# A change to a kernel

A Trainium2 kernel in raw Bass. Each change is traced through the code before it is run; then its result is given, and at the end why.

## The inputs

From the reference program:

~~~python
D_MODEL = 1024
BATCH = 1
SEQ = 2048
DEPTH = 1
HEAD_DIM = 64
NSA_HEADS = 8
NSA_KV_GROUPS = 2
NSA_GROUP_SIZE = NSA_HEADS // NSA_KV_GROUPS
CMP_BLOCK = 32
CMP_STRIDE = 16
CMP_HIDDEN = 128
SEL_BLOCK = 64
SEL_TOPK = 8
WINDOW = 512
NSA_Q_BLOCK = 64
FORCED_SCORE = 1e9
DIFF_HEADS = 4
DIFF_Q_BLOCK = 128
MOE_GROUPS = 4
EXPERTS_PER_GROUP = 4
N_EXPERTS = MOE_GROUPS * EXPERTS_PER_GROUP
MOE_TOPK = 2
EXPERT_FF = D_MODEL // 8
RMS_EPS = 1e-6
SUBLN_EPS = 1e-5
NEG_INF = -1e30
N_ALIBI_HEADS = NSA_HEADS + DIFF_HEADS
NSA_Q_COLS = NSA_HEADS * HEAD_DIM
NSA_KV_COLS = NSA_KV_GROUPS * HEAD_DIM
NSA_GATE_COLS = 3 * NSA_HEADS
DIFF_QK_COLS = DIFF_HEADS * 2 * HEAD_DIM
DIFF_V_COLS = DIFF_HEADS * 2 * HEAD_DIM
IN_COLS = NSA_Q_COLS + 6 * NSA_KV_COLS + NSA_GATE_COLS + 2 * DIFF_QK_COLS + DIFF_V_COLS + 2 * D_MODEL
kernel_name = 'hybrid_nsa_diffattn_hier_moe'
_drawn_inputs = setup_inputs
def setup_inputs(seed: int = 0) -> dict:
    key = jax.random.key(seed)
    ks = jax.random.split(key, 24)
    D, L, HD = D_MODEL, DEPTH, HEAD_DIM
    def nrm(k, shape, scale):
        return jax.random.normal(k, shape, jnp.float32) * scale
    def gain(k, shape):
        return 1.0 + 0.02 * jax.random.normal(k, shape, jnp.float32)
    return {
        'x': nrm(ks[0], (BATCH, SEQ, D), 1.0),
        'norm1_g': gain(ks[1], (L, D)),
        'w_in': nrm(ks[2], (L, D, IN_COLS), D ** -0.5),
        'cmp_pe': nrm(ks[3], (L, 2, CMP_BLOCK, HD), 0.02),
        'cmp_w1': nrm(ks[4], (L, 2, CMP_BLOCK * HD, CMP_HIDDEN), (CMP_BLOCK * HD) ** -0.5),
        'cmp_b1': nrm(ks[5], (L, 2, CMP_HIDDEN), 0.02),
        'cmp_w2': nrm(ks[6], (L, 2, CMP_HIDDEN, HD), CMP_HIDDEN ** -0.5),
        'cmp_b2': nrm(ks[7], (L, 2, HD), 0.02),
        'diff_lambda': nrm(ks[8], (L, 4, HD), 0.1),
        'diff_subln_g': gain(ks[9], (L, 2 * HD)),
        'w_branch_a': nrm(ks[10], (L, NSA_HEADS * HD, D), (NSA_HEADS * HD) ** -0.5),
        'w_branch_b': nrm(ks[11], (L, DIFF_HEADS * 2 * HD, D), (DIFF_HEADS * 2 * HD) ** -0.5),
        'w_out': nrm(ks[12], (L, D, D), D ** -0.5),
        'norm2_g': gain(ks[13], (L, D)),
        'router_grp_w': nrm(ks[14], (L, D, MOE_GROUPS), D ** -0.5),
        'router_grp_b': nrm(ks[15], (L, MOE_GROUPS), 0.01),
        'router_exp_w': nrm(ks[16], (L, D, MOE_GROUPS, EXPERTS_PER_GROUP), D ** -0.5),
        'router_exp_b': nrm(ks[17], (L, MOE_GROUPS, EXPERTS_PER_GROUP), 0.01),
        'exp_w_gate': nrm(ks[18], (L, N_EXPERTS, D, EXPERT_FF), D ** -0.5),
        'exp_w_up': nrm(ks[19], (L, N_EXPERTS, D, EXPERT_FF), D ** -0.5),
        'exp_w_down': nrm(ks[20], (L, N_EXPERTS, EXPERT_FF, D), EXPERT_FF ** -0.5),
        'final_norm_g': gain(ks[21], (D,)),
    }
def setup_inputs(seed=0):
    import zlib
    import numpy as np
    out = dict(_drawn_inputs(seed))
    spreads = {}
    factors = {'cmp_pe': 22.096,
     'cmp_b1': 8.0,
     'cmp_b2': 5.906,
     'diff_subln_g': 3.529,
     'router_grp_b': 64.0,
     'router_exp_b': 21.008,
     'final_norm_g': 7.514,
     'norm2_g': 3.836}
    for name, (base, spread) in spreads.items():
        noise = np.random.default_rng([zlib.crc32(name.encode()), seed]).standard_normal(out[name].shape)
        drawn = base * np.exp(spread * noise) if base else spread * noise
        out[name] = __import__('jax').numpy.asarray(drawn.astype(out[name].dtype))
    for name, factor in factors.items():
        out[name] = (out[name] * factor).astype(out[name].dtype)
    return out
~~~

## The kernel

This version passes the check below. Parts that the changes do not touch are left out, as marked.

~~~python
from contextlib import contextmanager
import numpy as np
from concourse.alu_op_type import AluOpType
D = 1024
T = 2048
P = 128
HD = 64
DT = D // P
NT = T // P
NCH = T // 512
NSA_HEADS, GROUPS, PAIRS = 8, 2, 4
DIFF_HEADS = 4
# ... lines 13 to 16 left out
NBLK = T // SEL_BLOCK
# ... lines 18 to 26 left out
T_Q, T_KC, T_VC, T_KS, T_KW, T_DIFF, T_GATE = 0, 4, 5, 6, 7, 8, 16
# ... lines 28 to 41 left out
def norm_and_v_projection(nc, d, ident, half, xnT, sums, w, w_in, spilled, v_stored):
# ... lines 43 to 47 left out
    HALF, HK, HC, RING = NT // 2, DT // 2, VCOLS // 2, 6
    USED = (0, 2, 1, 5, 4, 6, 7)
    with ExitStack() as ctx:
        sem = ctx.enter_context(phase_semaphores(nc))
# ... lines 52 to 56 left out
        stat = ctx.enter_context(nc.sbuf_tensor("p1_stat", [P, 2, 4], fp32))
# ... lines 58 to 215 left out
            def turn(m):
                pe.wait_ge(xs_ready, m + 1)
                if m >= 1:
                    pe.wait_ge(xt_ready, 2 * m)
                for dt in range(DT):
                    mm = nc.tensor.transpose(tr[dt // 4][:, dt % 4, :], xs[:, m % 2, dt * P:(dt + 1) * P], ident[:])
                mm.then_inc(tr_ready, 1)
# ... lines 223 to 262 left out
def t_projection(nc, d, s, xnT, sums, w, w_in, spilled, v_stored):
# ... lines 264 to 268 left out
    HK, HT, QK, QT, UNITS = DT // 2, T // 2, DT // 4, 256, 8
    ROUNDS = 2 * UNITS
    NN = 7 * ROUNDS
    NC, RING = 6, 3
# ... lines 273 to 275 left out
    with ExitStack() as ctx:
        sem = ctx.enter_context(phase_semaphores(nc, [*w_in, *spilled, *v_stored]))
        sb = lambda name, shape: ctx.enter_context(nc.sbuf_tensor("p2_" + name, shape, fp32))
        w_more = sb("w_more", [P, 4, DT, P])
        outer = [sb(f"outer{k}", [P, 2, HK, P]) for k in range(3)]
        result, stored = s.result, s.stored
# ... lines 282 to 292 left out
        free = xnT[:, 0:HK, HT:T]
# ... lines 294 to 325 left out
        def wait_place(eng, n):
# ... lines 327 to 331 left out
            else:
                slot, use = final_block(u, *{0: (0, 0), 1: (1, 1), 3: (1, 0)}[i])
# ... lines 334 to 336 left out
        def _(sp):
# ... lines 338 to 359 left out
            def load_first():
                sp.wait_ge(made[2], 7 * (ROUNDS - 1))
                sp.wait_ge(made[3], 7 * (ROUNDS - 1))
                for u in (1, UNITS + 1):
                    for cols in range(2):
                        slot, use = final_block(u, 0, cols)
# ... lines 366 to 505 left out
        def _(dve):
# ... lines 507 to 525 left out
            def combine(n):
# ... lines 527 to 538 left out
                if i == 4:
                    slot, use = final_block(u, 0, 1)
# ... lines 541 to 595 left out
def load_chunk(sp, d, s, c):
    cols = slice(c * 512, (c + 1) * 512)
    sp.dma_start(s.cmp_dist[:, 4 * c:4 * c + 4, :], d["cmp_dist"][:, 4 * c:4 * c + 4, :]).then_inc(s.cmp_dist_in[c], 16)
    sp.dma_start(s.q[:, :, cols], d["qkT"][0:PAIRS, :, cols].rearrange("i p c -> p i c")).then_inc(s.q_in[c], 16)
def compress(nc, d, s, sem):
# ... lines 601 to 605 left out
    AX = mybir.AxisListType
    NJ = CMP_BLOCK // 2
    with ExitStack() as ctx:
# ... lines 609 to 614 left out
        spread = s.dist[:].rearrange("p (j h) -> p j h", h=CMP_HIDDEN)
        b1 = ctx.enter_context(nc.sbuf_tensor("c_b1", [P, 2], fp32))
        w2 = ctx.enter_context(nc.sbuf_tensor("c_w2", [P, 2, P], fp32))
        w2v = ctx.enter_context(nc.sbuf_tensor("c_w2v", [P, HD], fp32))
        b2k = ctx.enter_context(nc.sbuf_tensor("c_b2k", [P, 1], fp32))
        b2v = ctx.enter_context(nc.sbuf_tensor("c_b2v", [P, P], fp32))
        bias = ctx.enter_context(nc.sbuf_tensor("c_bias", [P, 2], fp32))
# ... lines 622 to 628 left out
        cleared = sem("c_cleared")
        w1_in = [s.w1_first_in, sem("c_w1_in1")]
        raw_in = [[s.raw_first_in, sem("c_raw_in01")], [sem("c_raw_in10"), sem("c_raw_in11")]]
        pe_in = s.pe_in
        even_ready = sem("c_even_ready")
        small_in = sem("c_small_in")
        spread_ready = sem("c_spread_ready")
        pe_w1_ready = sem("c_pe_w1_ready")
        pb_ready = sem("c_pb_ready")
        bias_ready = sem("c_bias_ready")
        ph_ready = sem("c_ph_ready")
        hid_zero = sem("c_hid_zero")
        hid_ready = sem("c_hid_ready")
        pkv_ready = sem("c_pkv_ready")
        block = ctx.enter_context(nc.Block())
        @block.sync
        def _(sp):
# ... lines 646 to 656 left out
            NC, UNITS = len(s.stored), 2 * T_GATE // 4
            for slot in range(NC):
                sp.wait_ge(s.stored[slot], 16 * len([n for n in range(4 * 2 * UNITS) if n % NC == slot]))
        @block.tensor
        def _(pe):
# ... lines 662 to 684 left out
            for g in range(GROUPS):
                mm = nc.tensor.matmul(pv[:, g * HD:(g + 1) * HD], hid[:, 2 + g, :], w2v[:], start=True, stop=True)
            mm.then_inc(pkv_ready, 1)
        @block.vector
        def _(dve):
            nc.vector.memset(hid[:, :, NCMP:P], 0.0).then_inc(hid_zero, 1)
            nc.vector.memset(s.kc[:, NCMP:P], 0.0).then_inc(cleared, 1)
            nc.vector.memset(ones[:], 1.0)
            dve.wait_ge(pe_in, 16)
            for v in range(2):
# ... lines 695 to 697 left out
                nc.vector.tensor_tensor(spread, w1[v], pe_sb[:, v, :].unsqueeze(2).to_broadcast([P, NJ, CMP_HIDDEN]),
                                        ALU.mult).then_inc(spread_ready, 1)
                dve.wait_ge(spread_ready, v + 1)
                nc.vector.tensor_reduce(pe_w1[:, v, :], spread.rearrange("p j h -> p h j"), AX.X, ALU.add).then_inc(pe_w1_ready, 1)
# ... lines 702 to 704 left out
                nc.vector.tensor_tensor(bias[:, v:v + 1], pb[:, v:v + 1], b1[:, v:v + 1], ALU.add).then_inc(bias_ready, 1)
            dve.wait_ge(pkv_ready, 1)
            dve.wait_ge(cleared, 1)
            for g in range(GROUPS):
                rows = slice(g * HD, (g + 1) * HD)
                nc.vector.tensor_scalar(s.kc[rows, 0:NCMP], pk[rows, 0:NCMP], b2k[rows, :], None, ALU.add)
            nc.vector.tensor_tensor(s.vc[:], pv[:, 0:P], b2v[:], ALU.add)
        @block.scalar
        def _(act):
            for v, g in ((0, 1), (1, 0), (1, 1)):
                load_raw(nc.scalar, d, raw[v][g], v, g, 1).then_inc(raw_in[v][g], 16)
            for v in range(2):
                for g in range(GROUPS):
                    act.wait_ge(raw_in[v][g], 32)
                    nc.scalar.activation(even[v][g], raw[v][g].rearrange("p (b r) -> p r b", r=CMP_STRIDE)[:, 0:CMP_STRIDE:2, :],
                                         ACT.Copy).then_inc(even_ready, 1)
            act.wait_ge(hid_zero, 1)
            for v in range(2):
                act.wait_ge(bias_ready, v + 1)
                for g in range(GROUPS):
                    act.wait_ge(ph_ready, 2 * v + g + 1)
                    nc.scalar.activation(hid[:, 2 * v + g, 0:NCMP], ph[2 * v + g][:, 0:NCMP], ACT.Gelu_apprx_tanh,
                                         bias=bias[:, v:v + 1]).then_inc(hid_ready, 1)
def compressed_attention(nc, d, s, sem):
    from concourse import mybir
    from contextlib import ExitStack
    fp32 = mybir.dt.float32
    ALU = mybir.AluOpType
    ACT = mybir.ActivationFunctionType
# ... lines 734 to 759 stand in the diff
        pq = [ctx.enter_context(nc.psum_tensor(f"a_pq{k}", [P, GROUPS, 4, P], fp32)) for k in range(2)]
        pt = [ctx.enter_context(nc.psum_tensor(f"a_pt{g}", [P, 4, P], fp32)) for g in range(GROUPS)]
# ... lines 762 to 771 stand in the diff
        @block.sync
        def _(sp):
            load_chunk(sp, d, s, 1)
            sp.dma_start(s.overlap[:], d["overlap"]).then_inc(s.select_in, 16)
# ... lines 776 to 815 stand in the diff
                for g in range(GROUPS):
                    mask_row(s, nc.gpsimd.tensor_tensor, 0, j, g).then_inc(s.b_first_masked, 1)
        @block.tensor
        def _(pe):
            def scores(n):
                c, i = steps[n]
                w = width(n)
                if i == 0:
                    pe.wait_ge(s.q_in[c], 16)
                if n >= 2:
                    pe.wait_ge(added, n - 1)
                for j in range(4):
                    t = (4 * c + j) * P
                    for g in range(GROUPS):
# ... lines 830 to 881 stand in the diff
                c, i = steps[n]
                act.wait_ge(neg_ready, n + 1)
# ... lines 884 to 917 stand in the diff
            def link(op):
                count[0] += 1
                op.then_inc(chain, 1)
                dve.wait_ge(chain, count[0])
            def maxima(n):
                c, i = steps[n]
                w = width(n)
                dve.wait_ge(scored, n + 1)
# ... lines 926 to 932 stand in the diff
                dve.wait_ge(added, n + 1)
                nc.vector.tensor_reduce(stat[:, n % 4, 0], x, AX.X, ALU.max).then_inc(maxed, 1)
# ... lines 935 to 948 stand in the diff
                    nc.vector.tensor_tensor(rate, total, s.cmp_valid[:, 0:4].unsqueeze(1).to_broadcast([P, GROUPS, 4]), ALU.mult).then_inc(rate_ready, 1)
                else:
                    nc.vector.reciprocal(rate, total).then_inc(rate_ready, 1)
# ... lines 952 to 973 stand in the diff
                link(op)
                for j in range(4):
                    op = nc.vector.match_replace(imp[:, g, j, :], top[:, g, j, :], imp[:, g, j, :], NEG)
                link(op)
                nc.vector.tensor_scalar(s.mask[:, g, ts, :], x, NEG, NEG, ALU.not_equal, ALU.mult).then_inc(chosen, 1)
# ... lines 979 to 990 stand in the diff
def sel_at(k):
    return 0 if k % 2 == 0 else SELW - (2 * PAIR_ORDER[k] + 2) * P
def load_queries(sp, d, s, k):
    p = PAIR_ORDER[k]
    sp.dma_start(s.b_q[k % 2][:], d["qkT"][0:PAIRS, :, p * 2 * P:(p + 1) * 2 * P].rearrange("i p c -> p i c")).then_inc(s.b_q_in[k % 2], 16)
def load_distances(sp, d, s, k):
    for j in range(2):
        n = (2 * PAIR_ORDER[k] + j + 1) * P
        for g in range(GROUPS):
            sp.dma_start(s.b_sel[:, j, g, sel_at(k):sel_at(k) + n], d["dist"][:, T - n:T]).then_inc(s.b_dist_in[k % 2], 16)
def mask_row(s, add, k, j, g):
    t = 2 * PAIR_ORDER[k] + j
    n = 2 * (t + 1)
    x = s.b_sel[:, j, g, sel_at(k):sel_at(k) + (t + 1) * P].rearrange("p (b c) -> p b c", c=SEL_BLOCK)
    return add(x, x, s.mask[:, g, t, 0:n].unsqueeze(2).to_broadcast([P, n, SEL_BLOCK]), AluOpType.add)
def chunks_of(start, count):
    return [(k, min(512, start + count - k)) for k in range(start, start + count, 512)]
# ... lines 1008 to 1016 left out
def sparse_plan():
    units = [(p, i) for p in PAIR_ORDER for i in range(PAIRS)]
    flats, segs, first, last_sel, end = [], [], [], [], []
# ... lines 1020 to 1033 left out
    NF, NS = len(flats), len(segs)
# ... lines 1035 to 1039 left out
    at = [0] * NS
    room, c = RATE, 10 ** 9
    for n in reversed(range(NS)):
# ... lines 1043 to 1050 left out
    for n in range(NS):
        u, b = segs[n][0], segs[n][1]
        free = -2 if u < 2 else ((last_sel[u - 2] if b == "S" else end[u - 2] - 2) + 1) // 2
        at[n] = max(at[n], free, at[n - 1] if n else -2)
        assert at[n] + 2 <= wanted[(u, b)], (n, segs[n], at[n], wanted[(u, b)])
    return units, flats, segs, first, last_sel, end, cycles, at
def copiers(flats, segs, cycles, seg_cycle):
# ... lines 1058 to 1069 left out
    for c in range(cycles):
        dve = max(dve - CYCLE, 0) + scaling.get(c, 0)
        act = max(act - CYCLE, 0) + exping.get(c, 0)
        for f in (2 * c, 2 * c + 1):
            if f >= len(flats):
                continue
# ... lines 1076 to 1082 left out
def sparse_attention(nc, d, s):
# ... lines 1084 to 1088 left out
    AX = mybir.AxisListType
    units, flats, segs, first, last_sel, end, cycles, seg_cycle = sparse_plan()
    NU, NF, NS = len(units), len(flats), len(segs)
    NP = len(PAIR_ORDER)
    slopes = [2.0 ** (-8.0 * (h + 1) / N_ALIBI) for h in range(NSA_HEADS)]
# ... lines 1094 to 1101 left out
    segs_of = lambda u, b: [n for n in range(NS) if segs[n][0] == u and segs[n][1] == b]
    last_seg = {(u, b): segs_of(u, b)[-1] for u in range(NU) for b in "SW"}
    rows_done = [n for n in range(NS) if n + 1 == NS or segs[n + 1][0:3] != segs[n][0:3]]
# ... lines 1105 to 1107 left out
    for n in range(NS):
# ... lines 1109 to 1112 left out
    last_unit = [PAIRS * k + PAIRS - 1 for k in range(NP)]
    final = cycles + 2
    with ExitStack() as ctx:
        sb = lambda name, shape: ctx.enter_context(nc.sbuf_tensor("b_" + name, shape, fp32))
        wdist, q, sel, q_in, dist_in = s.b_wdist, s.b_q, s.b_sel, s.b_q_in, s.b_dist_in
        prob_s = [sb(f"prob_s{k}", [P, GROUPS, T]) for k in range(4)]
        prob_w = [sb(f"prob_w{k}", [P, GROUPS, WINDOW + P]) for k in range(4)]
        probT = sb("probT", [P, 4, 512])
        scales = sb("scales", [P, 2, 512])
        part = sb("part", [P, 2, 512])
        y = sb("y", [P, 2, 2 * P])
        RING = 4
        seg_max = sb("seg_max", [P, RING, 2, 2, GROUPS, 2])
        neg = sb("neg", [P, RING, 2, 2, GROUPS])
        total = sb("total", [P, RING, 2, 2, GROUPS])
        rate = sb("rate", [P, 2, 2, 2, GROUPS, HD])
        pq = [ctx.enter_context(nc.psum_tensor(f"b_pq{g}", [P, 1024], fp32)) for g in range(GROUPS)]
        pt = [ctx.enter_context(nc.psum_tensor(f"b_pt{k}", [P, 512], fp32)) for k in range(2)]
        po = [ctx.enter_context(nc.psum_tensor(f"b_po{k}", [P, 512], fp32)) for k in range(2)]
        ya_in, stored = ([nc.alloc_semaphore(f"b_{n}{b}") for b in range(2)] for n in ("ya_in", "stored"))
        masked, scores_ready, scaled, max_ready, exp_done, inverted, rate_ready, turned, dve_copied, act_copied, \
            used, out_done, half_summed, y_ready = (nc.alloc_semaphore("b_" + n) for n in (
# ... lines 1135 to 1139 left out
        def copied(eng, f):
# ... lines 1141 to 1145 left out
        def _(sp):
# ... lines 1147 to 1151 left out
            def load_compressed(u):
                p, i = units[u]
                if u >= 2:
                    sp.wait_ge(stored[u % 2], 16 * (u // 2))
                sp.dma_start(y[:, u % 2, :], d["ycT"][i][:, p * 2 * P:(p + 1) * 2 * P]).then_inc(ya_in[u % 2], 16)
            def store(u):
                p, i = units[u]
                sp.wait_ge(y_ready, u + 1)
                sp.dma_start(d["yaT"][i][:, p * 2 * P:(p + 1) * 2 * P], y[:, u % 2, :]).then_inc(stored[u % 2], 16)
# ... lines 1161 to 1178 left out
        def _(pool):
# ... lines 1180 to 1184 left out
            def make_rates(u):
                p, i = units[u]
                gate = s.gates[:, 2 * p:2 * p + 2, :].rearrange("p t (g i b) -> p b t g i", g=GROUPS, b=3)
# ... lines 1188 to 1190 left out
                whole = [P, 2, GROUPS, HD]
# ... lines 1192 to 1194 left out
            def add_up(u):
                pool.wait_ge(out_done, u + 1)
                pool.wait_ge(ya_in[u % 2], 16 * (u // 2 + 1))
                out = y[:, u % 2, :]
                nc.gpsimd.tensor_tensor(out, out, part[:, u % 2, 0:2 * P], ALU.add).then_inc(half_summed, 1)
                pool.wait_ge(half_summed, u + 1)
                nc.gpsimd.tensor_tensor(out, out, part[:, u % 2, 2 * P:], ALU.add).then_inc(y_ready, 1)
# ... lines 1202 to 1213 left out
        def _(pe):
# ... lines 1215 to 1232 left out
            def turn(f):
                u, kind, kb, tiles = flats[f]
                p, i = units[u]
                if f >= 2:
                    copied(pe, f - 2)
                if kind in "SW" and (f == first[u] or kind != flats[f - 1][1]):
                    pe.wait_ge(exp_done, exps_of_unit[u] - (4 if kind == "S" else 0))
                if kind == "R":
                    pe.wait_ge(rate_ready, 2 * u + 2)
                    for k in range(2):
                        for j in range(2):
                            mm = nc.tensor.transpose(pt[f % 2][:, (2 * k + j) * P:(2 * k + j + 1) * P],
                                                     rate[:, u % 2, k, j].rearrange("p g e -> p (g e)"), s.ident[:])
                else:
                    for g in range(GROUPS):
                        for j in tiles:
                            lo = 0 if kind == "S" else max(0, 2 * p + j - WINDOW // P)
                            at = g * len(tiles) * P + tiles.index(j) * P
                            mm = nc.tensor.transpose(pt[f % 2][:, at:at + P],
                                                     slot(u, kind, j)[:, g, (kb - lo) * P:(kb - lo + 1) * P], s.ident[:])
                mm.then_inc(turned, 1)
            def values(f):
                u, kind, kb, tiles = flats[f]
                copied(pe, f)
                if f == first[u] and u >= 2:
                    pe.wait_ge(out_done, u - 1)
                v0 = V_SEL if kind == "S" else V_WIN
                o = (0 if kind == "S" else 2 * P) + tiles[0] * P
                w = len(tiles) * P
                for g in range(GROUPS):
                    mm = nc.tensor.matmul(po[u % 2][g * HD:(g + 1) * HD, o:o + w], s.vsw[:, kb, v0 + g * HD:v0 + (g + 1) * HD],
                                          probT[:, f % 4, g * w:(g + 1) * w],
                                          start=(f == first[u] or (kind == "W" and flats[f - 1][1] == "S")),
                                          stop=(flats[f + 1][1] != kind))
                mm.then_inc(used, 1)
# ... lines 1268 to 1277 left out
        def _(act):
            def exponential(n, g):
# ... lines 1280 to 1284 left out
                nc.scalar.activation(x, x, ACT.Exp, bias=neg[:, u % RING, k, j, g:g + 1],
                                     accum_out=total[:, u % RING, k, j, g:g + 1]).then_inc(exp_done, 1)
            def copy(f):
                u, kind, _, tiles = flats[f]
                act.wait_ge(turned, f + 1)
                if kind == "R":
                    if u >= 2:
                        act.wait_ge(out_done, u - 1)
                    nc.scalar.activation(scales[:, u % 2, :], pt[f % 2][:, :], ACT.Copy).then_inc(act_copied, 1)
                else:
                    w = GROUPS * len(tiles) * P
                    reuse = [x for x in blocks if x % 4 == f % 4 and x < f]
                    if reuse:
                        act.wait_ge(used, used_after[reuse[-1]])
                    nc.scalar.activation(probT[:, f % 4, 0:w], pt[f % 2][:, 0:w], ACT.Copy).then_inc(act_copied, 1)
# ... lines 1300 to 1308 left out
        def _(dve):
            def scale(n, g):
# ... lines 1311 to 1329 left out
                nc.vector.tensor_tensor_reduce(out=to, in0=pq[g][:, 0:nb * P], in1=away, scale=slopes[PAIRS * g + i],
                                               scalar=-3e38, op0=ALU.add, op1=ALU.max,
                                               accum_out=seg_max[:, u % RING, k, j, g, c:c + 1]).then_inc(scaled, 1)
# ... lines 1333 to 1342 left out
            def copy(f):
                u, kind, _, tiles = flats[f]
                w = GROUPS * len(tiles) * P
                dve.wait_ge(turned, f + 1)
                reuse = [x for x in blocks if x % 4 == f % 4 and x < f]
                if reuse:
                    dve.wait_ge(used, used_after[reuse[-1]])
                nc.vector.tensor_copy(probT[:, f % 4, 0:w], pt[f % 2][:, 0:w]).then_inc(dve_copied, 1)
# ... lines 1351 to 1373 left out
def differential_attention(nc, d, s):
# ... lines 1375 to 1379 left out
    AX = mybir.AxisListType
    SEG, LEAD, RING = 1024, 4, 8
# ... lines 1382 to 1391 left out
    NU, NS, NF = len(units), len(segs), len(flat)
# ... lines 1393 to 1411 left out
    with ExitStack() as ctx:
        sb = lambda name, shape: ctx.enter_context(nc.sbuf_tensor("d_" + name, shape, fp32))
# ... lines 1414 to 1417 left out
        bias = [sb(f"bias{b}", [P, T]) for b in range(2)]
        prob = [[sb(f"prob{m}{k}", [P, T]) for k in range((4, 3)[m])] for m in range(2)]
        probT = sb("probT", [P, 4, 4, P])
        square = sb("square", [P, P])
        seg_max = sb("seg_max", [P, RING, 2, 2])
        stat = sb("stat", [P, RING, 8])
# ... lines 1424 to 1426 left out
        pt = [ctx.enter_context(nc.psum_tensor(f"d_pt{k}", [P, 4, P], fp32)) for k in range(2)]
        po = [ctx.enter_context(nc.psum_tensor(f"d_po{k}", [P, 512], fp32)) for k in range(2)]
        in_sem = [[nc.alloc_semaphore(f"d_in{b}{c}") for c in range(NCH)] for b in range(2)]
        vals_in = [[nc.alloc_semaphore(f"d_vals_in{b}{c}") for c in range(NCH)] for b in range(2)]
        bias_ready, scores_ready, scaled, max_ready, exp_done, inverted, ratio_ready, combined, turned, \
            copied, used, out_done, squared, lam_step, lam_exp, rms_step = (nc.alloc_semaphore("d_" + n) for n in (
# ... lines 1433 to 1450 left out
                        sp.dma_start(q[b][:, cols], d["qkT"][2 * h + T_DIFF][:, cols]).then_inc(in_sem[b][c], 16)
                        sp.dma_start(keys[b][:, cols], d["qkT"][2 * h + T_DIFF + 1][:, cols]).then_inc(in_sem[b][c], 16)
# ... lines 1453 to 1499 left out
            def turn(f):
                u, k, w = flat[f]
                pe.wait_ge(combined, f + 1)
                if f >= 2:
                    pe.wait_ge(copied, f - 1)
                for j in range(w // P):
                    mm = nc.tensor.transpose(pt[f % 2][:, j, :], prob[0][u % 4][:, k + j * P:k + (j + 1) * P], s.ident[:])
                mm.then_inc(turned, 1)
            def values(f):
                u, k, w = flat[f]
                pe.wait_ge(copied, f + 1)
                if f == f_first[u] and u >= 2:
                    pe.wait_ge(out_done, u - 1)
                    pe.wait_ge(squared, u - 1)
                h, t, _, _ = units[u]
                for c in range(NCH):
                    if opens.get((h, c)) == u and f == f_first[u]:
                        pe.wait_ge(vals_in[h % 2][c], 16 * (h // 2 + 1))
                for j in range(w // P):
                    mm = nc.tensor.matmul(po[u % 2][:, 0:P], probT[:, f % 4, j, :], vals[units[u][0] % 2][:, k // P + j, :],
                                          start=(k == 0 and j == 0), stop=(f + 1 == f_end[u] and j == w // P - 1))
                mm.then_inc(used, 1)
# ... lines 1522 to 1541 left out
            def copy(f):
                w = flat[f][2] // P
                act.wait_ge(turned, f + 1)
                if f >= 4:
                    act.wait_ge(used, f - 3)
                nc.scalar.activation(probT[:, f % 4, 0:w, :], pt[f % 2][:, 0:w, :], ACT.Copy).then_inc(copied, 1)
# ... lines 1548 to 1624 left out
def transpose_branches(nc, d, s):
# ... lines 1626 to 1630 left out
    steps = [(k, c) for k in range(DIFF_HEADS) for c in range(NCH)]
    LAST, BANKS, NORM_AFTER = DIFF_HEADS - 1, 4, 3
    with ExitStack() as ctx:
# ... lines 1634 to 1636 left out
        var_ready, rstd_ready, normed, b_turned = (nc.alloc_semaphore("t_" + n) for n in ("var_ready", "rstd_ready", "normed", "b_turned"))
        b_copied = [nc.alloc_semaphore(f"t_b_copied{k}") for k in range(2)]
# ... lines 1639 to 1694 left out
MERGE_STEPS = [(c, m) for c in range(NCH) for m in range(DT)]
# ... lines 1696 to 1709 left out
    NS, OUT_RING, SUMS_FROM = len(MERGE_STEPS), 4, 2 * DT
    with ExitStack() as ctx:
        stage = ctx.enter_context(nc.sbuf_tensor("m_stage", [P, OUT_RING, 512], fp32))
        part = ctx.enter_context(nc.sbuf_tensor("m_part", [P, 2, 2, 512], fp32))
        zeros = s.b_q[0][:].rearrange("p i c -> p (i c)")
        ps = [[ctx.enter_context(nc.psum_tensor(f"m_ps{b}{k}", [P, 512], fp32)) for k in range(2)] for b in range(2)]
        zeroed, y_cleared, sig_ready, y_ready, gated, summed = (nc.alloc_semaphore("m_" + n) for n in (
            "zeroed", "y_cleared", "sig_ready", "y_ready", "gated", "summed"))
        stored = [nc.alloc_semaphore(f"m_stored{b}") for b in range(OUT_RING)]
# ... lines 1719 to 1802 left out
        sem = ctx.enter_context(phase_semaphores(nc))
        sb = lambda name, shape: ctx.enter_context(nc.sbuf_tensor("o_" + name, shape, fp32))
        w = s.w_out
        ts = s.ts
# ... lines 1807 to 1811 left out
        stat = sb("stat", [P, 2, 4])
        ps = [ctx.enter_context(nc.psum_tensor(f"o_ps{b}", [P, 512], fp32)) for b in range(RING)]
        pt = [ctx.enter_context(nc.psum_tensor(f"o_pt{k}", [P, 4, P], fp32)) for k in range(2)]
# ... lines 1815 to 1908 left out
            def turn(n):
                pe.wait_ge(xg_ready, n + 1)
                if n >= 1:
                    pe.wait_ge(xgT_ready, n)
                for dt in range(DT):
                    mm = nc.tensor.transpose(pt[dt // 4][:, dt % 4, :], xg[:, n % 2, dt * P:(dt + 1) * P], s.ident[:])
                mm.then_inc(turned, 1)
# ... lines 1916 to 1956 left out
            def copy(n):
                act.wait_ge(turned, n + 1)
                if n >= 1:
                    act.wait_ge(logits_ready, n)
                for k in range(2):
                    cp = nc.scalar.activation(xgT[:, 4 * k:4 * k + 4, :], pt[k][:], ACT.Copy)
                cp.then_inc(xgT_ready, 1)
# ... lines 1964 to 2021 left out
ROUTE_CONST = ("before", "tokens", "steps_of", "lane", "tile_doubles", "tile_numbers")
# ... lines 2023 to 2038 left out
    AX = mybir.AxisListType
    NX = NG * NE
    with ExitStack() as ctx:
        sem = ctx.enter_context(phase_semaphores(nc))
        def sb(name, shape):
            return ctx.enter_context(nc.sbuf_tensor("r_" + name, shape, fp32))
        ones = sb("ones", [P, P])
        constants = [sb(n, [P, k]) for n, k in zip(ROUTE_CONST, (P, NT, NT, P, MAXT + 1, MAXT + 1))]
        before, tokens, steps_of, lane, doubles, numbers = constants
        best, exps, total = sb("best", [P, NT, 1]), sb("exps", [P, NT, NG]), sb("total", [P, NT, 1])
# ... lines 2049 to 2065 left out
        weight = sb("weight", [P, NT, 2])
# ... lines 2067 to 2069 left out
        const_in, chain, exp_ready, group_ready, counted, hot_ready, table_ready, index_copied = (
            sem("r_" + n) for n in ("const_in", "chain", "exp_ready", "group_ready", "counted", "hot_ready", "table_ready", "index_copied"))
# ... lines 2072 to 2107 left out
            def link(op):
                count[0] += 1
                op.then_inc(chain, 1)
                dve.wait_ge(chain, count[0])
# ... lines 2112 to 2231 left out
        def sb(name, shape, dt=fp32):
            return ctx.enter_context(nc.sbuf_tensor("e_" + name, shape, dt))
# ... lines 2234 to 2241 left out
        py = [ctx.enter_context(nc.psum_tensor(f"e_py{k}", [P, 512], fp32)) for k in range(2)]
# ... lines 2243 to 2377 left out
        stat = ctx.enter_context(nc.sbuf_tensor("f_stat", [P, NT, 4], fp32))
        gain_in = nc.alloc_semaphore("f_gain_in")
        y_in = [nc.alloc_semaphore(f"f_y_in{b}") for b in range(NB)]
        stored = nc.alloc_semaphore("f_stored")
        paired, added, ss_ready, var_ready, rstd_ready, done = (nc.alloc_semaphore("f_" + n) for n in (
            "paired", "added", "ss_ready", "var_ready", "rstd_ready", "done"))
# ... lines 2384 to 2453 left out
        def sb(scope, name, shape, dt=fp32):
            return scope.enter_context(nc.sbuf_tensor(name, shape, dt))
        s = OnChip()
        s.ident = sb(ctx, "ident", [P, P])
# ... lines 2458 to 2495 left out
                s.ks = sb(nsa, "ks", [P, T])
                s.kw = sb(nsa, "kw", [P, T])
# ... lines 2498 to 2501 left out
                s.b_wdist = sb(nsa, "b_wdist", [P, WINDOW + P])
                s.b_q_in = [nc.alloc_semaphore(f"b_q_in{b}") for b in range(2)]
                s.b_dist_in = [nc.alloc_semaphore(f"b_dist_in{b}") for b in range(2)]
                s.b_const_in = nc.alloc_semaphore("b_const_in")
                s.kept_in = nc.alloc_semaphore("kept_in")
# ... lines 2507 to 2510 left out
                    s.vc = sb(cmp, "vc", [P, P])
# ... lines 2512 to 2514 left out
                    s.overlap = sb(cmp, "overlap", [P, NBLK])
# ... lines 2516 to 2554 left out
        s.weight = sb(ctx, "weight", [P, MAXT])
# ... lines 2556 to 2572 left out
    nq, kc, vc, ks, vs, kw, vw, ngate, dq, dk, dv, ga, gb = np.split(w_in, cuts[:-1], axis=1)
# ... lines 2574 to 2617 left out
    slopes = (2.0 ** (-8.0 * np.arange(1, N_ALIBI + 1) / N_ALIBI)).astype(np.float32) * np.float32(HD ** 0.5)
# ... lines 2619 to 2637 left out
    keep, force = ~forced & ~future, np.where(future, -1.0, np.where(forced, FORCED, 0.0))
# ... lines 2639 to 2651 left out
~~~

## The check

Each version is built for the chip and then run in the instruction-level simulator with its race detector on. The run must end, and the outputs must be finite and agree with the reference within bounds. A version can fail by a data race, a semaphore race, a deadlock, NaN or inf, wrong values, a read of memory that it has not written, or a refusal by the build. The simulator fills memory that was never written with NaN and refuses most reads of bytes that still belong to an earlier tile. The race detector takes semaphore waits and drains, with what follows from them, as order. Queue order serves between TensorE's matmuls and transposes, except in the row-tile case below; on another engine it does not order a compute instruction's write after an earlier compute instruction's read, whatever the distance. It also counts as data races, when nothing orders them, two engines on one PSUM bank and 32-partition quadrant, reads included; two matmuls from different row tiles of one tiling mode into one bank and quadrant; and two Pool instructions in which different Q7 cores both read or both write the same 16 partitions, the cores being counted from each operand's start partition. A wait on an engine's compute instruction covers its earlier compute instructions. Most reads of SBUF or PSUM bytes last written under another tensor's name are refused, padding included.

## Change 1, to the kernel above

~~~diff
--- before.py
+++ after.py
@@ -734,26 +734,17 @@
     AX = mybir.AxisListType
     steps = [(c, i) for c in range(NCH) for i in range(PAIRS)]
     NS = len(steps)
-    LAST = NS + 5
+    LAST = NS + 3
     slopes = [2.0 ** (-8.0 * (h + 1) / N_ALIBI) for h in range(NSA_HEADS)]
-    sel_turn = {PAIRS * c + 5: c for c in range(NCH)}
-    sel_product = {PAIRS * c + 6: c for c in range(NCH)}
-    sel_choice = {PAIRS * c + 7 + g: (c, g) for c in range(NCH) for g in range(GROUPS)}
-    step_use, sum_use, uses = {}, {}, 0
-    for n in range(LAST):
-        if n < NS:
-            step_use[n], uses = uses, uses + 1
-        if n in sel_turn:
-            sum_use[sel_turn[n]], uses = uses, uses + 1
+    sel_choice = {PAIRS * c + PAIRS + 1 + g: (c, g) for c in range(NCH) for g in range(GROUPS)}
     with ExitStack() as ctx:
         sb = lambda name, shape: ctx.enter_context(nc.sbuf_tensor("a_" + name, shape, fp32))
         prob = [sb(f"prob{k}", [P, GROUPS, 4, P]) for k in range(4)]
-        gated = [sb(f"gated{k}", [P, GROUPS, 4, P]) for k in range(2)]
-        plain = sb("plain", [P, GROUPS, 4, P])
-        pbar = [sb(f"pbar{k}", [P, GROUPS, 4, P]) for k in range(2)]
         probT = sb("probT", [P, 2, GROUPS, 512])
-        sumT = sb("sumT", [P, GROUPS, 512])
+        factor = sb("factor", [P, 2, 512])
         y = sb("y", [P, 2, 512])
+        part = sb("part", [P, 2, GROUPS, 4, NBLK])
+        seen = sb("seen", [P, 2, GROUPS, 4, NBLK])
         imp = sb("imp", [P, GROUPS, 4, NBLK])
         top = sb("top", [P, GROUPS, 4, SEL_TOPK])
         stat = sb("stat", [P, 4, 5, GROUPS, 4])
@@ -762,10 +753,10 @@
         po = ctx.enter_context(nc.psum_tensor("a_po", [P, 512], fp32))
         pi = ctx.enter_context(nc.psum_tensor("a_pi", [P, GROUPS, 4, NBLK], fp32))
         stored = [sem(f"a_stored{b}") for b in range(2)]
-        cleared, scored, added, maxed, neg_ready, exp_done, chain, rate_ready, gate_done, plain_ready, summed, turned, copied, valued, \
-            evicted, weighed, chosen, gates_ready = (sem("a_" + n) for n in (
-                "cleared", "scored", "added", "maxed", "neg_ready", "exp_done", "chain", "rate_ready", "gate_done", "plain_ready", "summed",
-                "turned", "copied", "valued", "evicted", "weighed", "chosen", "gates_ready"))
+        scored, added, maxed, neg_ready, exp_done, chain, rate_ready, weight_ready, turned, copied, spread, factor_ready, valued, evicted, \
+            seen_by_head, weighed, summed, chosen, gates_ready = (sem("a_" + n) for n in (
+                "scored", "added", "maxed", "neg_ready", "exp_done", "chain", "rate_ready", "weight_ready", "turned", "copied", "spread",
+                "factor_ready", "valued", "evicted", "seen_by_head", "weighed", "summed", "chosen", "gates_ready"))
         block = ctx.enter_context(nc.Block())
         def width(n):
             return 32 * (steps[n][0] + 1)
@@ -776,40 +767,30 @@
             sp.dma_start(s.keep_force[:], d["sel_keep_force"]).then_inc(s.select_in, 16)
             load_chunk(sp, d, s, 2)
             load_chunk(sp, d, s, 3)
-            sp.dma_start(s.ks[:], d["qkT"][T_KS]).then_inc(s.kept_in, 16)
-            sp.dma_start(s.kw[:], d["qkT"][T_KW]).then_inc(s.kept_in, 16)
-            for k in range(2):
-                load_queries(sp, d, s, k)
-            for k in range(2):
-                load_distances(sp, d, s, k)
-            sp.dma_start(s.b_wdist[:], d["win_dist"]).then_inc(s.b_const_in, 16)
             for n, (c, i) in enumerate(steps):
                 sp.wait_ge(evicted, n + 1)
                 sp.dma_start(d["ycT"][i][:, c * 512:(c + 1) * 512], y[:, n % 2, :]).then_inc(stored[n % 2], 16)
+                if n == 3:
+                    sp.dma_start(s.ks[:], d["qkT"][T_KS]).then_inc(s.kept_in, 16)
+                    sp.dma_start(s.kw[:], d["qkT"][T_KW]).then_inc(s.kept_in, 16)
+                if n in (4, 5):
+                    load_queries(sp, d, s, n - 4)
+                if n in (6, 8):
+                    load_distances(sp, d, s, (n - 6) // 2)
+                if n == 10:
+                    sp.dma_start(s.b_wdist[:], d["win_dist"]).then_inc(s.b_const_in, 16)
             for b in range(2):
                 sp.wait_ge(stored[b], 16 * NS // 2)
         @block.gpsimd
         def _(pool):
-            for x in gated + pbar:
-                nc.gpsimd.memset(x[:], 0.0).then_inc(cleared, 1)
-            def add_up(n):
+            for n in range(NS):
                 c, i = steps[n]
-                w = width(n)
-                rate = stat[:, n % 4, 3].unsqueeze(3).to_broadcast([P, GROUPS, 4, w])
-                acc = pbar[c % 2][:, :, :, 0:w]
-                pool.wait_ge(rate_ready, n + 1)
                 if i == 0:
-                    if c >= 2:
-                        pool.wait_ge(turned, sum_use[c - 2] + 1)
-                    nc.gpsimd.tensor_tensor(acc, prob[n % 4][:, :, :, 0:w], rate, ALU.mult).then_inc(summed, 1)
-                else:
-                    pool.wait_ge(summed, n)
-                    nc.gpsimd.tensor_tensor(plain[:, :, :, 0:w], prob[n % 4][:, :, :, 0:w], rate, ALU.mult).then_inc(plain_ready, 1)
-                    pool.wait_ge(plain_ready, n - c)
-                    nc.gpsimd.tensor_tensor(acc, acc, plain[:, :, :, 0:w], ALU.add).then_inc(summed, 1)
-            pool.wait_ge(cleared, 4)
-            for n in range(NS):
-                add_up(n)
+                    continue
+                pool.wait_ge(weighed, n + 1)
+                if n >= 2:
+                    pool.wait_ge(summed, n - c - 1)
+                nc.gpsimd.tensor_tensor(seen[:, c % 2], seen[:, c % 2], part[:, n % 2], ALU.add).then_inc(summed, 1)
             pool.wait_ge(s.b_dist_in[0], 64)
             pool.wait_ge(chosen, GROUPS * (2 * PAIR_ORDER[0] // 4 + 1))
             for j in range(2):
@@ -830,52 +811,51 @@
                         rows = slice(g * HD, (g + 1) * HD)
                         mm = nc.tensor.matmul(pq[n % 2][:, g, j, 0:w], s.q[rows, i, t:t + P], s.kc[rows, 0:w], start=True, stop=True)
                 mm.then_inc(scored, 1)
-            def turn(x, use):
-                if use >= 1:
-                    pe.wait_ge(copied, use)
+            def turn(n):
+                w = width(n)
+                pe.wait_ge(exp_done, n + 1)
+                if n >= 1:
+                    pe.wait_ge(copied, n)
                 for g in range(GROUPS):
                     for j in range(4):
-                        mm = nc.tensor.transpose(pt[g][:, j, :], x[:, g, j, :], s.ident[:])
+                        mm = nc.tensor.transpose(pt[g][0:w, j, :], prob[n % 4][:, g, j, 0:w], s.ident[:])
                 mm.then_inc(turned, 1)
-            def values(n):
-                pe.wait_ge(copied, step_use[n] + 1)
+            def spread_weights(n):
+                pe.wait_ge(weight_ready, n + 1)
                 if n >= 1:
                     pe.wait_ge(evicted, n)
+                for j in range(4):
+                    mm = nc.tensor.transpose(po[:, j * P:(j + 1) * P], stat[:, n % 4, 4, :, j:j + 1].to_broadcast([P, GROUPS, HD]), s.ident[:])
+                mm.then_inc(spread, 1)
+            def values(n):
+                w = width(n)
+                pe.wait_ge(copied, n + 1)
+                pe.wait_ge(factor_ready, n + 1)
                 for g in range(GROUPS):
-                    mm = nc.tensor.matmul(po[g * HD:(g + 1) * HD, :], s.vc[:, g * HD:(g + 1) * HD], probT[:, n % 2, g, :], start=True, stop=True)
+                    mm = nc.tensor.matmul(po[g * HD:(g + 1) * HD, :], s.vc[0:w, g * HD:(g + 1) * HD], probT[0:w, n % 2, g, :], start=True, stop=True)
                 mm.then_inc(valued, 1)
-            def importance(c):
-                pe.wait_ge(copied, sum_use[c] + 1)
-                if c == 0:
+            def importance(n):
+                w = width(n)
+                if n == 0:
                     pe.wait_ge(s.select_in, 32)
-                if c >= 1:
-                    pe.wait_ge(weighed, c)
+                if n >= 1:
+                    pe.wait_ge(weighed, n)
                 for g in range(GROUPS):
                     for j in range(4):
-                        mm = nc.tensor.matmul(pi[:, g, j, :], sumT[:, g, j * P:(j + 1) * P], s.overlap[:], start=True, stop=True)
-                mm.then_inc(valued, 1)
+                        mm = nc.tensor.matmul(pi[:, g, j, :], probT[0:w, n % 2, g, j * P:(j + 1) * P], s.overlap[0:w, :], start=True, stop=True)
+                mm.then_inc(seen_by_head, 1)
             scores(0)
             scores(1)
-            for n in range(LAST):
+            for n in range(NS + 1):
                 if n + 2 < NS:
                     scores(n + 2)
                 if n < NS:
-                    pe.wait_ge(gate_done, n + 1)
-                    turn(gated[n % 2], step_use[n])
-                if 1 <= n <= NS:
+                    turn(n)
+                if n >= 1:
                     values(n - 1)
-                if n in sel_turn:
-                    c = sel_turn[n]
-                    pe.wait_ge(summed, PAIRS * c + PAIRS)
-                    turn(pbar[c % 2], sum_use[c])
-                if n in sel_product:
-                    importance(sel_product[n])
-        values_at, weights_at, count = {}, {}, 0
-        for n in range(LAST):
-            if 1 <= n <= NS:
-                values_at[n - 1] = count = count + 1
-            if n in sel_product:
-                weights_at[sel_product[n]] = count = count + 1
+                    importance(n - 1)
+                if n < NS:
+                    spread_weights(n)
         @block.scalar
         def _(act):
             def exponentials(n):
@@ -884,34 +864,31 @@
                 for g in range(GROUPS):
                     for j in range(4):
                         x = prob[n % 4][:, g, j, 0:width(n)]
-                        op = nc.scalar.activation(x, x, ACT.Exp, bias=stat[:, n % 4, 1, g, j:j + 1], scale=slopes[PAIRS * g + i])
+                        op = nc.scalar.activation(x, x, ACT.Exp, bias=stat[:, n % 4, 1, g, j:j + 1], scale=slopes[PAIRS * g + i],
+                                                  accum_out=stat[:, n % 4, 2, g, j:j + 1])
                 op.then_inc(exp_done, 1)
-            def copy(out, use, free):
-                act.wait_ge(turned, use + 1)
-                if free:
-                    act.wait_ge(valued, free)
+            def copy(n):
+                w = width(n)
+                act.wait_ge(turned, n + 1)
+                if n >= 2:
+                    act.wait_ge(seen_by_head, n - 1)
                 for g in range(GROUPS):
-                    op = nc.scalar.activation(out[:, g, :], pt[g][:].rearrange("p a b -> p (a b)"), ACT.Copy)
+                    op = nc.scalar.activation(probT[0:w, n % 2, g, :], pt[g][0:w].rearrange("p a b -> p (a b)"), ACT.Copy)
                 op.then_inc(copied, 1)
-            def evict(n):
-                act.wait_ge(valued, values_at[n])
+            def keep_factor(n):
+                act.wait_ge(spread, n + 1)
                 if n >= 2:
-                    act.wait_ge(stored[n % 2], 16 * (n // 2))
-                nc.scalar.activation(y[:, n % 2, :], po[:], ACT.Copy).then_inc(evicted, 1)
+                    act.wait_ge(evicted, n - 1)
+                nc.scalar.activation(factor[:, n % 2, :], po[:], ACT.Copy).then_inc(factor_ready, 1)
             act.wait_ge(s.vsw_in, 16)
             nc.scalar.activation(s.gates[:], s.vsw[:, :, V_GATE:V_DIFF], ACT.Sigmoid).then_inc(gates_ready, 1)
             exponentials(0)
             exponentials(1)
-            for n in range(LAST):
-                if n < NS:
-                    copy(probT[:, n % 2], step_use[n], values_at[n - 2] if n >= 2 else 0)
-                if 1 <= n <= NS:
-                    evict(n - 1)
-                if n in sel_turn:
-                    c = sel_turn[n]
-                    copy(sumT, sum_use[c], weights_at[c - 1] if c >= 1 else 0)
+            for n in range(NS):
+                copy(n)
                 if n + 2 < NS:
                     exponentials(n + 2)
+                keep_factor(n)
         @block.vector
         def _(dve):
             count = [0]
@@ -926,7 +903,7 @@
                 if i == 0:
                     dve.wait_ge(s.cmp_dist_in[c], 16)
                 if n >= 4:
-                    dve.wait_ge(summed, n - 3)
+                    dve.wait_ge(turned, n - 3)
                 x = prob[n % 4][:, :, :, 0:w]
                 away = s.cmp_dist[:, 4 * c:4 * c + 4, 0:w].unsqueeze(1).to_broadcast([P, GROUPS, 4, w])
                 nc.vector.tensor_tensor(x, pq[n % 2][:, :, :, 0:w], away, ALU.add).then_inc(added, 1)
@@ -935,14 +912,11 @@
                 dve.wait_ge(maxed, n + 1)
                 nc.vector.scalar_tensor_tensor(out=stat[:, n % 4, 1], in0=stat[:, n % 4, 0], scalar=0.1 * NEG if c == 0 else 2 * NEG,
                                                in1=s.cmp_slope[:, i], op0=ALU.max, op1=ALU.mult).then_inc(neg_ready, 1)
-            def gate(n):
+            def rates(n):
                 c, i = steps[n]
-                w = width(n)
-                x = prob[n % 4][:, :, :, 0:w]
                 total, rate, weight = (stat[:, n % 4, k] for k in (2, 3, 4))
                 by = s.gates[:, 4 * c:4 * c + 4, :].rearrange("p t (g i b) -> p b i g t", g=GROUPS, b=3)[:, 0, i]
                 dve.wait_ge(exp_done, n + 1)
-                link(nc.vector.tensor_reduce(total, x, AX.X, ALU.add))
                 if c == 0:
                     link(nc.vector.tensor_scalar(total, total, 0.5, None, ALU.max))
                     link(nc.vector.reciprocal(total, total))
@@ -952,22 +926,31 @@
                 dve.wait_ge(rate_ready, n + 1)
                 if n == 0:
                     dve.wait_ge(gates_ready, 1)
-                link(nc.vector.tensor_tensor(weight, rate, by, ALU.mult))
+                nc.vector.tensor_tensor(weight, rate, by, ALU.mult).then_inc(weight_ready, 1)
+            def evict(n):
+                dve.wait_ge(valued, n + 1)
+                dve.wait_ge(factor_ready, n + 1)
                 if n >= 2:
-                    dve.wait_ge(turned, step_use[n - 2] + 1)
-                nc.vector.tensor_tensor(gated[n % 2][:, :, :, 0:w], x, weight.unsqueeze(3).to_broadcast([P, GROUPS, 4, w]), ALU.mult).then_inc(gate_done, 1)
+                    dve.wait_ge(stored[n % 2], 16 * (n // 2))
+                nc.vector.tensor_tensor(y[:, n % 2, :], po[:], factor[:, n % 2, :], ALU.mult).then_inc(evicted, 1)
+            def weigh(n):
+                c, i = steps[n]
+                rate = stat[:, n % 4, 3].unsqueeze(3).to_broadcast([P, GROUPS, 4, NBLK])
+                dve.wait_ge(seen_by_head, n + 1)
+                if i != 0 and n >= 2:
+                    dve.wait_ge(summed, max(0, len([m for m in range(n - 1) if steps[m][1] != 0])))
+                nc.vector.tensor_tensor(seen[:, c % 2] if i == 0 else part[:, n % 2], pi[:], rate, ALU.mult).then_inc(weighed, 1)
             def choose(c, g):
                 ts = slice(4 * c, 4 * c + 4)
                 x = imp[:, g]
                 if g == 0:
-                    dve.wait_ge(valued, weights_at[c])
+                    dve.wait_ge(summed, (PAIRS - 1) * (c + 1))
                     if c == 0:
                         dve.wait_ge(s.select_in, 32)
                     if c >= 1:
                         dve.wait_ge(chosen, GROUPS * c)
                     whole = [P, GROUPS, 4, NBLK]
-                    nc.vector.tensor_tensor(imp[:], pi[:], s.keep[:, ts, :].unsqueeze(1).to_broadcast(whole), ALU.mult).then_inc(weighed, 1)
-                dve.wait_ge(weighed, c + 1)
+                    link(nc.vector.tensor_tensor(imp[:], seen[:, c % 2], s.keep[:, ts, :].unsqueeze(1).to_broadcast(whole), ALU.mult))
                 link(nc.vector.tensor_tensor(x, x, s.force[:, ts, :], ALU.add))
                 for j in range(4):
                     op = nc.vector.max(top[:, g, j, :], imp[:, g, j, :])
@@ -979,12 +962,14 @@
             dve.wait_ge(s.cmp_const_in, 32)
             maxima(0)
             maxima(1)
-            dve.wait_ge(cleared, 2)
             for n in range(LAST):
                 if n < NS:
-                    gate(n)
+                    rates(n)
                 if n + 2 < NS:
                     maxima(n + 2)
+                if 1 <= n <= NS:
+                    evict(n - 1)
+                    weigh(n - 1)
                 if n in sel_choice:
                     choose(*sel_choice[n])
 SELW = 20 * P
~~~

### Trace

1. Hunks in order.
- Setup: LAST becomes 19, the use tables go, and `sel_choice` keys become 5, 6, 9, 10, 13, 14, 17, 18. `gated`, `plain`, `pbar`, `sumT` go; `factor`, `part`, `seen` arrive.
- Semaphores: 18 names become 19.
- SP: loads for the next phase move between the stores.
- Pool: clears and probability sums become small adds on `seen`.
- PE: `turn` reads `prob`, narrowed to `w`; `spread_weights` writes `po`; `importance` runs per head.
- ACT: `accum_out`, narrowed `copy`, `keep_factor` instead of `evict`.
- DVE: `maxima` waits on `turned`, `rates` replaces `gate`, `evict` and `weigh` are added, and `choose` reads `seen`.

2. Space. Removed: gated 8 KiB, plain 4, pbar 8, sumT 4. Added: factor 4, part 2, seen 2. SBUF use shrinks. PSUM: pq takes 4 banks, pt 2, po 1, pi 1 KiB in 1 bank. That is 8, as before. The 19 attribute names match the 19 strings in order.

3. Does a reader meet unwritten bytes now that nothing is cleared? `turn` writes `pt[g][0:w, j, :]` from `prob[..., 0:w]`, which `maxima` and the exponentials fill over 0:w. `copy` reads `pt[g][0:w]` and writes `probT[0:w]`. `values` and `importance` use rows 0:w of `probT`, `s.vc` and `s.overlap`. With w = 32, 64, 96, 128 every span matches. `s.vc[:]` is written whole in `compress`; overlap sits behind `select_in` 32, which needs both DMAs. `pi` has all 32 columns of each (g, j) written.

4. `prob` reuse. `maxima(n)` waits `turned >= n - 3`, which is `turn(n-4)`. For n=4 that is 1. Pool no longer reads `prob`; its readers are DVE (before exp), ACT in place, and PE. `turned` follows `exp_done`, so all of them are covered.

5. `pt` and `probT`. `turn(n)` waits `copied >= n`, so copy(n-1) has finished. `copy(n)` waits `seen_by_head >= n - 1`, meaning importance(n-2); PE issues values(n-2) ahead of it, so the wait covers both readers of slot n%2. At n=2 the value is 1, correct.

6. `po` now has four visitors. spread(n) waits `evicted >= n`; ACT reads after `spread >= n+1`; values(n) waits `factor_ready >= n+1`; DVE reads after `valued >= n+1`; then spread(n+1) waits `evicted >= n+1`. No two engines touch the bank together. The K=128 transpose and a K=32 matmul on one bank are separated by a semaphore too, so row tiles raise nothing. Within `values` the two groups write partitions 0-63 and 64-127, different quadrants.

7. `pi`: importance(n) waits `weighed >= n`, so weigh(n-1) has read it. Its eight matmuls start at row 0 and write disjoint columns; each is a single complete product, so the clearing of accumulate bits by later starts loses nothing.

8. `factor`: `keep_factor(n)` waits `evicted >= n-1`, i.e. evict(n-2), the last reader of slot n%2. `y`: evict(n) waits `stored[n%2] >= 16*(n//2)`; for n=2 that is 16, store 0. SP's final waits of 128 each match eight stores.

9. `stat` slots are reused after four steps. Total (index 2): ACT rewrites it in exponentials(n+4) after `neg_ready >= n+5`, which comes from DVE iteration n+2, later than rates(n). Rate (3) is now read late, by weigh(n) in iteration n+1. Can rates(n+4) overwrite it unordered, since DVE queue order does not order a write after a read? rates(n+4) waits `exp_done >= n+5`; ACT got there through `neg_ready` of maxima(n+4), issued after weigh(n), so a semaphore path exists. Weight (4) is read by PE spread(n); evict(n) waits `factor_ready`, which follows `spread`. Index 1 is read by ACT before `exp_done`. All are ordered.

10. Does `accum_out` give the old total? It sums exponentials over exactly 0:w, one [P,1] output per (g, j). The scalar page says the accumulator sums fp32 results along the free dim. `exp_done` on the eighth covers the others. For c=0 the 0.5 clamp and the valid product remain, the clamp linked, the product waited for through `rate_ready`.

11. `part` and `seen`. weigh(1) fills part[1]; weigh(2) waits `summed >= 0`; weigh(3) waits 1, the add of step 1, the last reader of part[1]. At n=6: m in 0..4 with i != 0 gives 1, 2, 3, so 3, and part[0] was last read by step 2's add (4 is an opener). At n=15: m in 0..13 gives 10, which includes step 13. Pool at n waits `n - c - 1`: n=2 gives 1, n=5 gives 3, n=15 gives 11, each the count of prior adds. `weighed >= n+1` covers the opener's write of `seen` as well.

12. Opener reuse: weigh(8) writes seen[0] in iteration 9 without its own wait. The adds of c=0 were waited for by choose(0,0) in iteration 5 (`summed >= 3`), and that choose's read of `seen[0]` is linked, so DVE itself waited. weigh(12) writes seen[1] in iteration 13; choose(1,0) ran in iteration 9 with `summed >= 6`. Both close.

13. `choose`: `imp` is rewritten after `chosen >= 2c`; its product is now linked, replacing the old `weighed` wait. Group 1, one iteration later, relies on that same link. Last keys 17 and 18 lie within range(19), and choose(3,0) waits 12, available after weigh(15) in iteration 16.

14. Deadlock search, iteration n. PE issues scores(n+2), turn(n), values(n-1), importance(n-1), spread(n). DVE: rates(n), maxima(n+2), evict(n-1), weigh(n-1). ACT: copy(n), exponentials(n+2), keep_factor(n). values(n-1) needs factor n-1, from spread(n-1), one trip earlier. spread(n) needs rates(n) and evict(n-1), both after values(n-1). maxima(n+2) needs scores(n+2), first in the trip, and turn(n-2). keep_factor(n) needs spread(n), and nothing ACT does earlier depends on it. At n=16 PE runs values(15) and importance(15) only, and DVE evict(15). There is no cycle.

15. Operand rules. `evict` and `weigh` each have one PSUM input and one SBUF input; Pool touches SBUF only. `spread_weights` passes `stat[...].to_broadcast([P, GROUPS, HD])`, a [128, 2, 64] input with a zero step, to a [128, 128] output. Dim 0 is still the partition and the later dims are element steps, so the encoding allows it. Whether the builder wants a two-dimensional transpose input is not decided by printed lines; the Trainium skill does not say. Output row g*64+e holds weight[token, g, j], matching `po` rows and columns.

16. Moved loads: `b_dist_in[0]` still receives four DMAs, 64, at n=6; Pool waits for it after its adds, and SP's progress does not need Pool's mask rows. `chosen` does not depend on the DMA.

17. Values: scaling by rate after the overlap product, and by weight after the value product, is the same algebra; only rounding differs, which could flip a near tie in the top eight.

18. Weighing: no race, cycle or stale read was found. The riskiest new access is the shared `po` bank, closed by `pe.wait_ge(factor_ready, n + 1)` and `pe.wait_ge(evicted, n)`. What remains is the builder's view of the broadcast transpose input. A pass is forecast.

Verdict before the run: it passes the check (chance of passing: 82 in 100).

### Result

The version was refused by the build.

~~~text
AssertionError: matmul: the stationary operand (lhsT) lowers to [[160, 128], [4, 2], [0, 64]], which must be a [K, M] pattern with exactly one free dimension (got 3 dims including the partition dim); slice or rearrange lhsT so its free dims merge (the compiler back end: "RHS AP can only have one free dimension")
  line 2511, in program: compressed_attention(nc, d, s, sem)
  line 799, in compressed_attention: @block.tensor
  line 858, in _: spread_weights(n)
  line 828, in spread_weights: mm = nc.tensor.transpose(po[:, j * P:(j + 1) * P], stat[:, n % 4, 4, :, j:j + 1].to_broadcast([P, GROUPS, HD]), s.ident[:])
~~~

## Trying a fix

Step 15 raised this input but left it undecided. The added `spread_weights` passes `stat[:, n % 4, 4, :, j:j + 1].to_broadcast([P, GROUPS, HD])` as the stationary operand. A partition of `stat` holds 4*5*2*4 = 160 elements, hence [160, 128]; the groups lie 4 apart, hence [4, 2]; each weight repeats 64 times, hence [0, 64]. Steps 4 and 0 cannot merge, so two free dims remain where one is allowed. A repair must supply a [K, M] pattern with one free dim and the same result. Issuing one transpose per group drops [4, 2] and needs no new buffer or semaphore; its 64 output rows go to that group's half of `po`. The stationary slices in `turn`, `values` and `importance` have one free dim already.

~~~diff
--- before.py
+++ after.py
@@ -826,5 +826,7 @@
                     pe.wait_ge(evicted, n)
                 for j in range(4):
-                    mm = nc.tensor.transpose(po[:, j * P:(j + 1) * P], stat[:, n % 4, 4, :, j:j + 1].to_broadcast([P, GROUPS, HD]), s.ident[:])
+                    for g in range(GROUPS):
+                        mm = nc.tensor.transpose(po[g * HD:(g + 1) * HD, j * P:(j + 1) * P],
+                                                 stat[:, n % 4, 4, g, j:j + 1].to_broadcast([P, HD]), s.ident[:])
                 mm.then_inc(spread, 1)
             def values(n):
~~~

Each stationary operand becomes [[160, 128], [0, 64]], with one free dim. The eight transposes fill the same `po` elements, all with K = 128, and the increment on the last covers the rest, so counts and space stay unchanged. The output halves start at partitions 0 and 64, as in `values`. The risks are a refusal of the zero step in the weights and a later fault such as a near tie in the selection; a pass remains likelier. Chance of passing: 80 in 100.

The patched version was refused by the build.

~~~text
DOES NOT COMPILE: (Matmult: I-8929)Source Kernel "kernel:"File "kernel.py",line 829 [INTERNAL_ERROR] [NCC_IBIR151] PSUM partition on transpose matrix multiplication outputs must be 0, got partition 64 instead!
[cut]
~~~

### A second try, on top of the first

The first cause was right: the complaint about free dims is gone. The patch fell short, because it moved a transpose's output to a place that a transpose may not use. The printed part of the message, which is cut after its first stack frames, asks for PSUM partition 0 and got 64. That is g = 1 of `spread_weights`: `po[g * HD:(g + 1) * HD, ...]` starts at 1 * 64. The other transposes of this phase, in `turn`, start at partition 0. A repair must keep one free dim per stationary operand and still reach partitions 64 to 127. A plain matmul by `s.ident` gives lhsT.T @ ident, the same weights in the same places, and `values` already writes a matmul at partition 64. Building a 128-column copy for one transpose would need another buffer and another ordering.

~~~diff
--- before.py
+++ after.py
@@ -827,6 +827,6 @@
                 for j in range(4):
                     for g in range(GROUPS):
-                        mm = nc.tensor.transpose(po[g * HD:(g + 1) * HD, j * P:(j + 1) * P],
-                                                 stat[:, n % 4, 4, g, j:j + 1].to_broadcast([P, HD]), s.ident[:])
+                        mm = nc.tensor.matmul(po[g * HD:(g + 1) * HD, j * P:(j + 1) * P],
+                                              stat[:, n % 4, 4, g, j:j + 1].to_broadcast([P, HD]), s.ident[:], start=True, stop=True)
                 mm.then_inc(spread, 1)
             def values(n):
~~~

A plain matmul may start its output at partition 64, as `values` shows, and the zero-step operand keeps one free dim. Each of the eight products is complete in itself, so clearing of accumulate bits by a later start loses nothing, and the waits are unchanged. Finite weights times ones and zeros give the weights back. What remains is a possible refusal of the zero step or a wrong selection at a near tie; a pass is likelier. Chance of passing: 82 in 100.

The patched version passed the check.

The run confirms that the build accepts a zero-step stationary operand with one free dim and a plain matmul at partition 64, and that the values agree within bounds; the patched version was not run on a chip. The patch cures the fault for the check. It adds no wait and keeps the change, giving up only the transpose mode and the single product per `j`. No other printed place in this phase needs the same mend.

## Why change 1 failed

Two rules decide the case, both taken from the build's messages. Outside the DoubleRow perf modes, a stationary operand must lower to a [K, M] pattern with exactly one free dimension. The message asks that the free dims merge; two dims of more than one element each can be written as one [step, count] pair only if the outer step equals the inner step times the inner count. A transpose in float32, as here, must write its output from PSUM partition 0, while a plain matmul may start higher, as `values` does.

Before the change neither rule was at risk. The vector engine applied the weight, with the broadcast as an elementwise input of `tensor_tensor`, and the tensor engine transposed `x[:, g, j, :]`, one free dim, into `pt[g][:, j, :]` from partition 0.

On a chip. The build refuses this version, so no program exists and nothing reaches a chip.

The trace in hindsight. Step 15 failed. It saw the `[128, 2, 64]` input with a zero step, noted that "the encoding allows it", and left the two-dimensional input as "not decided by printed lines". It argued from the general form of an access pattern, which is not enough for a stationary operand, and did not compute the steps or ask whether they merge. Step 18 then ranked the shared `po` bank as the riskiest access, though it kept the builder's view of the broadcast as what remained open.

The printed code gave a hint, though not the rule. `sparse_attention` flattens its operand with `rate[:, u % 2, k, j].rearrange("p g e -> p (g e)")` before transposing, over memory whose two dims are contiguous. The other printed transposes pass inputs with one free dim.

The first try met the first rule and ran into the second, which the trace had no cause to consider: its single transpose per `j` started at partition 0. Splitting the output by group brought in partition 64.

One clause of step 14 does not hold: it puts both `rates(n)` and evict(n-1) after values(n-1), but `rates(n)` comes before evict(n-1) in the vector queue and waits on `exp_done`, not on `valued`. The finding of no cycle does not depend on that clause. The near tie raised in step 17 remains in the patched version, which passed the value check.

To carry over. When a change feeds a broadcast or multi-axis slice to a transpose or as a matmul's stationary operand, write out its [step, count] pairs and check that the free dims merge into one; a zero-step broadcast inside a stepped axis does not. When the operand is then split, check the output's start partition too: a transpose in float32, as here, must write from PSUM partition 0, where a plain float32 matmul may start at 64.
